# A change to a kernel

A Trainium2 kernel in raw Bass. Each change is traced through the code before it is run; then its result is given, and at the end why.

## The inputs

From the reference program:

~~~python
D_MODEL = 1024
BATCH = 1
SEQ = 1024
DEPTH = 1
N_MIXERS = 3
CONF_CONV_WIDTH = 31
POOL_WINDOWS = (2, 4, 8, 16)
POOL_GROUPS = len(POOL_WINDOWS)
POOL_GROUP_DIM = D_MODEL // POOL_GROUPS
SHORT_CONV_WIDTH = 3
FFN_CONV_WIDTH = 3
D_FF = 2816
RMS_EPS = 1e-6
LN_EPS = 1e-5
N_A = (DEPTH + N_MIXERS - 1) // N_MIXERS
N_B = (DEPTH + N_MIXERS - 2) // N_MIXERS
N_C = (DEPTH + N_MIXERS - 3) // N_MIXERS
GRID_W = 64
CTX_LEN = 256
D_HYENA = 512
HYENA_ORDER = 2
FILTER_EMB = 33
FILTER_WIDTH = 64
FILTER_TARGET = 1e-2
FAST_DECAY_PCT = 0.3
SLOW_DECAY_PCT = 1.5
N_HEADS = 4
HEAD_DIM = 64
D_ATTN = N_HEADS * 2 * HEAD_DIM
ROPE_BASE = 10000.0
Q_BLOCK = 128
D_FF_2 = ((8 * D_MODEL + 3 * 256 - 1) // (3 * 256)) * 256
EPS = 1e-6
OFF_Q = (HYENA_ORDER + 1) * D_HYENA
OFF_K = OFF_Q + D_ATTN
OFF_V = OFF_K + D_ATTN
OFF_G = OFF_V + D_ATTN
N_COLS = OFF_G + 2 * D_MODEL
_drawn_inputs = setup_inputs
def setup_inputs(seed=0):
    out = dict(first_inputs(seed))
    for name, value in second_inputs(seed + 1).items():
        if name != "x":
            out[name + "_2"] = value
    return out
def setup_inputs(seed=0):
    import zlib
    import numpy as np
    out = dict(_drawn_inputs(seed))
    spreads = {}
    factors = {'norm_pre_mix': 3.341,
     'norm_post_mix': 3.104,
     'norm_post_ffn': 3.889,
     'a_pw1_b': 7.538,
     'a_dw_b': 4.524,
     'a_ln_g': 2.956,
     'a_ln_b': 8.0,
     'a_pw2_b': 4.796,
     'f_dw_b': 6.905,
     'b_ada_2': 3.563,
     'g_mix_pre_2': 2.903,
     'g_mix_post_2': 4.299,
     'g_ffn_pre_2': 2.918,
     'g_ffn_post_2': 4.327,
     'hy_conv_b_2': 8.0,
     'hy_f_freq_2': 8.0,
     'lambda_q1_2': 4.681,
     'lambda_k1_2': 55.733,
     'att_subln_g_2': 36.738,
     'lambda_q2_2': 8.0,
     'lambda_k2_2': 8.0}
    for name, (base, spread) in spreads.items():
        noise = np.random.default_rng([zlib.crc32(name.encode()), seed]).standard_normal(out[name].shape)
        drawn = base * np.exp(spread * noise) if base else spread * noise
        out[name] = __import__('jax').numpy.asarray(drawn.astype(out[name].dtype))
    for name, factor in factors.items():
        out[name] = (out[name] * factor).astype(out[name].dtype)
    return out
~~~

## The kernel

This version passes the check below. Parts that the changes do not touch are left out, as marked.

~~~python
import math
from contextlib import ExitStack
import numpy as np
import concourse.bass as bass
from concourse import mybir
F32 = mybir.dt.float32
F32R = mybir.dt.float32r
ALU = mybir.AluOpType
ACT = mybir.ActivationFunctionType
AX = mybir.AxisListType
T = 1024
D = 1024
ND = 8
NCTX = 256
FF = 22
CHUNKS = [range(0, 2)] + [range(a, a + 4) for a in range(2, 22, 4)]
NH = 4
KALL = T + NCTX
TAPS = 31
# ... lines 20 to 48 left out
QT = 8 * NH
# ... lines 50 to 68 left out
    for n, at in enumerate(steps):
# ... lines 70 to 110 left out
    def to(self, name, *key):
        return self._mark(name, key, 1)
    def land(self, name, *key):
        return self._mark(name, key, 16)
    def at(self, name, *key):
        return self.sems.get(STAGE_OF.get(name, name)), (self.known[(name, *key)] if self.sems else 0)
# ... lines 117 to 121 left out
    def wait_ge(self, sem, value):
        if sem is not None and value > self.seen.get(sem.name, 0):
            self.eng.wait_ge(sem, value)
            self.seen[sem.name] = value
class Counted:
    def then_inc(self, sem, by):
        return self
# ... lines 129 to 135 left out
        self.turn, self.next, self.place, self.before, self.last = range(n), 0, {}, {}, {}
    def only(self, *slots):
        self.turn, self.next = slots, 0
    def take(self, key, *free):
        self.put(self.turn[self.next % len(self.turn)], key, *free)
        self.next += 1
# ... lines 142 to 152 left out
        rows, cols = key
# ... lines 154 to 196 left out
            return "conv", i, TAPS - 2, 0 if len(group) == 2 else 512
def attention_turns():
    for n in range(QT + 4):
        hd, qt = n // 8, n % 8
# ... lines 201 to 213 stand in the diff
def pair_slots(s):
    for i in PAIRS[s]:
        for u in range(len(UNITS)):
            yield i, u
def down_steps():
    for c in range(LAST):
        for i in range(ND):
            yield c, i
# ... lines 222 to 245 left out
class Kernel:
# ... lines 247 to 249 left out
        self.W, self.weights = {}, []
        self.acc, self.tmp, self.aux = Ring(3), Ring(NTMP), (Ring(1), Ring(1))
        self.bank, self.half = Ring(4), Ring(6)
# ... lines 253 to 287 left out
    def at(self, *event):
        return self.marks.at(*event)
    def to(self, *event):
        return self.marks.to(*event)
    def land(self, *event):
        return self.marks.land(*event)
    def F(self, s, n=1024, off=0):
        return self.m.mf[:, int(s * SLOT) + off:int(s * SLOT) + off + n]
    def R(self, s, n=1024, off=0):
        return self.m.mr[:, int(s * SLOT) + off:int(s * SLOT) + off + n]
    def V(self, name, i=0, n=1):
        return self.m.vec[:, VOFF[name] + i:VOFF[name] + i + n]
    def COL(self, name, i=0, n=1):
        return self.m.col[name][:, i:i + n]
# ... lines 302 to 310 left out
    def S(self, i):
        return self.m.st[:, 1024 * i:1024 * i + 1024]
# ... lines 313 to 337 left out
        return self.bank.free(kind, jb) if (kind, jb) in self.bank.place else self.acc.free(kind, jb)
    def TMP(self, *key):
        if key[:2] == ("pre", "cx"):
            a = 512 + 256 * (key[2] % 3)
            return self.m.ex[:, a:a + 256]
        i = self.tmp.slot(*key)
        return self.m.tmp[:, SLOT * i:SLOT * i + SLOT]
# ... lines 345 to 385 left out
    def TAPS_OF(self, hl, step):
        return self.R(8 + 4 * hl, 12288).rearrange("p (n c) -> p n c", c=4096)[:, 0::2, 512 * step:512 * step + 512]
    def PM(self, hl):
        return self.R((24, 8)[hl], 4096).rearrange("p (n t c) -> p n t c", t=4, c=512)
    def LU(self):
        return self.F(12, 4096).rearrange("p (n t c) -> p n t c", t=4, c=512)
    def Z(self, hl):
        return self.R((16, 0)[hl], 8192).rearrange("p (n f c) -> p n f c", f=8, c=512)
    def attention_places(self):
        mr, mf, ps = self.m.mr, self.m.mf, self.m.ps
        sets = (8 * SLOT, 8 * SLOT + T + 2 * KALL, 16 * SLOT + EXTRA)
        low = 8 * SLOT + 2 * (T + 2 * KALL)
        ex = sets[2] + T + 2 * KALL
        assert low + KALL <= sets[2] and ex + 3 * KALL <= 24 * SLOT
        at = 28 * SLOT
# ... lines 401 to 406 stand in the diff
        self.SC = [ps[:, 1536 * i:1536 * i + KALL] for i in range(2)]
# ... lines 408 to 413 stand in the diff
        return self.at_[n // 2 % 2]
    def SUM0(self, n):
        return self.COL("l0", 8 * (n // 8 % 2) + n % 8)
    def STAT(self, n, i):
# ... lines 418 to 421 left out
    def weight(self, key, src, cols, split):
        self.W[key] = len(self.weights)
        self.weights.append((src, cols, split))
# ... lines 425 to 443 left out
        half, tmp, n = self.half, self.tmp, NEXT[s][0] if s in NEXT else None
# ... lines 445 to 495 left out
        acc, half, tmp, conv = self.acc, self.half, self.tmp, s == "f"
# ... lines 497 to 532 left out
        acc, half, tmp, d = self.acc, self.half, self.tmp, self.d
# ... lines 534 to 566 left out
    def plan(self):
        d, acc, tmp = self.d, self.acc, self.tmp
# ... lines 569 to 584 left out
        bank = self.bank
# ... lines 586 to 665 left out
        for o in range(2):
# ... lines 667 to 671 left out
            for tt in range(4):
                for w in range(2):
                    self.weight(("idft", o, tt, w), d["idft"][2 * tt + w], 1024, "pool")
                acc.take(("idft", o, tt), ("icopy", o, tt), ("ibut", o, tt, 1))
# ... lines 676 to 678 left out
                else:
                    tmp.take(("it", o, tt), ("ibut", o, tt, 1))
                    tmp.take(("is", o, tt), ("iturn", tt, 1))
                    self.aux_take(("iturn", tt), [("iz", tt, 0)], [("iz", tt, 1)])
        for c in range(4):
# ... lines 684 to 690 stand in the diff
            tmp.put(hd % 2, ("o", hd), ("olo", hd))
        for what in attention_turns():
            self.pt.take(what, *{"w": [("athi", *what[1:])], "cols": [("osum", *what[1:])], "spread": [("omul", *what[1:])]}[what[0]])
        for p in range(QT // 2):
            self.po.take(("po", p), ("store", p))
        for n, nm in enumerate(("hy_up", "att_up")):
# ... lines 697 to 709 left out
def tensor_program(e, k):
    w, m = Held(e), k.m
    ps, aux = m.ps, k.AUX()
    def product(j, kt, x, ready, outs, off=0, before={}):
        wh, wl = k.WH(j), k.WL(j)
# ... lines 715 to 742 left out
    def tile(key, kt, x, ready, before={}):
# ... lines 744 to 765 left out
        bank = k.MOD_ROW(kind, jb)
# ... lines 767 to 786 left out
    def first_columns(jb):
        hold_acc("m", jb)
        w.wait_ge(*k.at("ones", 0))
# ... lines 790 to 794 left out
    def modulation_turn(kind, jb):
# ... lines 796 to 798 left out
        w.wait_ge(*k.at("ident", 0))
# ... lines 800 to 810 left out
    def spread(s, out, roots, ready=None):
        w.wait_ge(*k.at(*(ready or ("rec", s))))
        w.wait_ge(*k.at("ident", 0))
# ... lines 814 to 816 left out
        ins.then_inc(*k.to("spread", s))
# ... lines 818 to 860 left out
    def half_spread(s, h, out, roots):
# ... lines 862 to 865 left out
        ins.then_inc(*k.to("spread", s, h))
# ... lines 867 to 1071 left out
    def turned(f):
        w.wait_ge(*k.at("hy2", f))
        w.wait_ge(*k.at("rev", f))
        w.wait_ge(*k.at("ident", 0))
# ... lines 1076 to 1093 left out
    for n, f in enumerate(W_STEPS):
# ... lines 1095 to 1103 left out
        if f == CX[1]:
            hold_aux("ctx", banks=(0,))
            w.wait_ge(*k.at("cxadd", 1, 3))
            e.matmul(aux[:, 0:256], m.ones[:, :], m.ex[:, 0:256], start=True, stop=True).then_inc(*k.to("ctxmm", 0))
# ... lines 1108 to 1153 left out
    for o in range(2):
# ... lines 1155 to 1158 left out
        for tt in range(4):
# ... lines 1160 to 1162 left out
            if o == 1:
                s = k.TMP("is", o, tt)
                for n in range(2):
                    hold_aux("iturn", tt, banks=(n,))
                    w.wait_ge(*k.at("ibut", o, tt, n))
                    for c in range(4):
                        ins = e.transpose(aux[:, 512 * n + 128 * c:512 * n + 128 * c + 128],
                                          s[:, 512 * n + 128 * c:512 * n + 128 * c + 128], m.ident[:, :])
                    ins.then_inc(*k.to("iturn", tt, n))
    def hold_pt(*key):
        for event in k.pt.free(*key):
            w.wait_ge(*k.at(*event))
# ... lines 1175 to 1186 stand in the diff
        ex = k.e1_at[n % 3]
        w.wait_ge(*k.at("atcomb", n, min(c, 1)))
        hold_pt("w", n, c)
        a, b = CHUNK[c]
        for x in range(a, b):
            ins = e.transpose(k.PT[:, 128 * (x - a):128 * (x - a) + 128], ex[:, 128 * x:128 * x + 128], m.ident[:, :])
        ins.then_inc(*k.to("atturn", n, c))
    def values(p, half, c0, c1):
        hd = p // 4
# ... lines 1196 to 1201 left out
                for event in k.po.free("po", p):
                    w.wait_ge(*k.at(*event))
        for c in range(5 * half + c0, 5 * half + c1):
            ins = e.matmul(k.PO, k.v_at[:, 128 * c:128 * c + 128], k.WEIGHTS(2 * p)[:, c, :], start=c == 0, stop=c == 9)
# ... lines 1206 to 1222 stand in the diff
    hold_aux("att")
    for n in range(QT + 4):
        hd, qt = n // 8, n % 8
        if n < QT:
            scores(n, 0)
        if 2 <= n < QT + 2:
            turn_weights(n - 2, 0)
        if n >= 4:
            values((n - 4) // 2, n % 2, 0, 3)
        if n < QT:
            scores(n, 1)
        if 2 <= n < QT + 2:
            turn_weights(n - 2, 1)
        if n >= 4:
            values((n - 4) // 2, n % 2, 3, 5)
        if 2 <= n < QT + 2:
            turn_weights(n - 2, 2)
        if 0 < hd < NH:
            if qt == 5:
                head_columns(hd - 1)
            if qt == 7:
                head_spread(hd - 1, 0)
        if hd > 1 and qt == 0:
            head_spread(hd - 2, 1)
    def hyena_tile(i):
        tile(("hy_up", i), 4, pairs(lambda kk: 8 + kk, lambda kk: 24 + kk), lambda kk: [("zsh", kk), ("zsl", kk)])
    hyena_tile(0)
    head_columns(NH - 1)
    hyena_tile(1)
    for half in range(2):
        head_spread(NH - 1, half)
# ... lines 1254 to 1286 left out
def scalar_program(e, k):
# ... lines 1288 to 1290 left out
    def split_to(n):
        nonlocal split
        while split < min(n, len(k.weights)):
            j = split
            if k.weights[j][2] in ("dve", "pool"):
                w.wait_ge(*k.at(f"raw{j % RAW}", j))
                for unit in k.half_before[j]:
                    w.wait_ge(*k.at("tile", unit))
                e.copy(k.WH(j), k.RAWT(j)).then_inc(*k.to("whi", j))
            split += 1
# ... lines 1301 to 1304 left out
    def modulation_row(kind, jb):
        nonlocal row_before
        rows = 1 if kind == "m" else 2
        bank = k.MOD_ROW(kind, jb)
# ... lines 1309 to 1311 left out
        e.copy(m.row[0:rows, :], bank[0:rows, 0:512]).then_inc(*k.to("mrow", kind, jb))
# ... lines 1313 to 1316 left out
    def root(s, eps, event, scale=1.0, src=m.ps[:, 3072:3080]):
        w.wait_ge(*k.at(*event))
        e.activation(k.COL("rs", 0, 8), src, ACT.Sqrt, bias=m.eps[eps], scale=scale).then_inc(*k.to("sqrt", *s))
# ... lines 1320 to 1330 left out
    def output_square(s, i, src, event, acc_free):
# ... lines 1332 to 1340 left out
        if s in ("pw2", "w_out") and i < ND - 1:
# ... lines 1342 to 1344 left out
            e.activation(k.TMP(*name), src, ACT.Square, scale=k.COL("gg", i)).then_inc(*k.to("aysq", s, i))
# ... lines 1346 to 1348 left out
    def project(s, out, bias, out_free, acc_free):
        abreast_weights((s, 0))
        for i in range(ND):
# ... lines 1352 to 1358 left out
            else:
                e.copy(out(i), k.ACC(s, i)).then_inc(*k.to("y", s, i))
            output_square(s, i, out(i), ("y", s, i), acc_free)
    def block_end(s, hi, shift, copy_free, after):
# ... lines 1363 to 1371 left out
        e.copy(k.S(0), k.ACC("res", s)).then_inc(*k.to("rcopy", s))
# ... lines 1373 to 1381 left out
    def operand_uppers(s, kks):
        thi, tlo = TPLACES[s][2:]
        for kk in kks:
            for t in (kk + 4, kk):
                w.wait_ge(*k.at("tsum", s, kk, 2))
                w.wait_ge(*k.at(f"st{t}", KEPT_AS[s]))
                e.copy(k.R(thi[t]), k.F(tlo[t])).then_inc(*k.to("thi2", s, t))
    def unit_upper(s, i, u):
        unit = (s + "_up", i, u)
        w.wait_ge(*k.at(*k.unit_ready(s, i, u)))
        for before in k.half_before[unit]:
            w.wait_ge(*k.at("tile", before))
        e.copy(k.WH(unit), k.UNIT(s, i, u)).then_inc(*k.to("whi", unit))
    def u_upper(s, f, slots):
        w.wait_ge(*k.at(f"p2_{f % 4}", s, f))
        w.wait_ge(*k.at(*u_place_free(k, s, f)))
        p = f % URING
        e.copy(k.R(slots[0][p]), k.F(slots[1][p])).then_inc(*k.to("uhi", s, f))
    def hyena(f):
        w.wait_ge(*k.at("tile", k.W["w_in", f]))
        hold_tmp("hy", f)
        e.activation(k.TMP("hy", f), k.ACC("w_in", f), ACT.Identity, bias=k.V("hyb", f),
                     scale=k.V("hyw", 3 * f + 1)).then_inc(*k.to("hy0", f))
# ... lines 1405 to 1414 left out
    def pairs_up(s, slots=None):
# ... lines 1416 to 1424 left out
        def last_tap(i, n):
# ... lines 1426 to 1433 left out
            e.activation(k.TMP("cv", i, n), src, ACT.Identity, bias=k.V("fdb", f), scale=k.V("fdw", 3 * f + 2)).then_inc(*k.to("cvb", i, n))
        def plain_copy(i, n):
            w.wait_ge(*k.at("cols", "xpw2", 0))
            e.copy(k.S(k.copied[i, n]), k.ACC(s + "_up", i, n)).then_inc(*k.to("tcopy", i, n))
# ... lines 1438 to 1564 left out
    def filter_step(s):
        o, step = s // 16, s % 16
        if step < 8:
# ... lines 1568 to 1570 left out
            for n in range(2):
# ... lines 1572 to 1574 left out
                e.copy(k.TAPS_OF(0, step)[:, n, :], k.BANK("taps", o, step, n)).then_inc(*k.to("thi", o, step, n))
# ... lines 1576 to 1580 left out
        e.copy(k.TMP("filt", o, kt, n)[:, 0:512], k.BANK("filt", o, kt, n, 0)).then_inc(*k.to("fcopy", o, kt, n))
# ... lines 1582 to 1586 left out
    for i in range(ND):
# ... lines 1588 to 1590 left out
        e.activation(k.TMP("x1sq", i) if i else k.S(0), k.F(i), ACT.Square).then_inc(*k.to("x1sq", i))
# ... lines 1592 to 1598 left out
    def first_tap(i):
# ... lines 1600 to 1606 left out
        e.activation(dst, k.U(i)[:, TAPS - 1:UW], ACT.Identity, bias=k.V("dwb", i),
                     scale=k.V("dww", TAPS * i + TAPS - 1)).then_inc(*k.to("conv0", i))
    def products(n):
        nonlocal made
        for i, tap in POOL_ORDER[made:made + n]:
# ... lines 1612 to 1617 left out
            e.activation(k.PROD(made), k.U(i)[:, tap:tap + T], ACT.Copy, scale=k.V("dww", TAPS * i + tap)).then_inc(*k.to("gmul", i, tap))
# ... lines 1619 to 1653 left out
    e.activation(k.COL("rs", 0, 8), k.COL("u", 0, 8), ACT.Sqrt, bias=m.eps[LN_EPS]).then_inc(*k.to("sqrt", "ln"))
    w.wait_ge(*k.at("spread", "mean"))
    e.copy(k.S(1), k.ACC("lnmean")).then_inc(*k.to("mean"))
    for i in range(ND):
# ... lines 1658 to 1662 left out
        e.copy(k.R(8 + i), t).then_inc(*k.to("lnhi", i))
# ... lines 1664 to 1668 left out
    def turned(f):
        b0 = aux[:, 0:512].rearrange("p (t c) -> p t c", c=128)
        b1 = aux[:, 512:1024].rearrange("p (t c) -> p t c", c=128)
        if f < 4:
            w.wait_ge(*k.at("turn", f, 0))
            e.copy(k.TMP("rev", f)[:, 512:1024].rearrange("p (t c) -> p t c", c=128), b0).then_inc(*k.to("hyL", f))
# ... lines 1675 to 1679 left out
        else:
            for n, bank in enumerate((b0, b1)):
# ... lines 1682 to 1684 left out
                e.copy(k.LU()[:, n, :, 128 * c:128 * c + 128], bank).then_inc(*k.to("lu", f, n))
    pairs_up("w")
    for n, f in enumerate(range(8)):
# ... lines 1688 to 1694 left out
        e.copy(k.TMP("rev", f)[:, 0:512], t[:, T - 1:511:-1]).then_inc(*k.to("rev", f))
# ... lines 1696 to 1704 left out
    def rotated_upper(f):
        w.wait_ge(*k.at("ropeadd", f))
        hold_tmp("kvhi", f)
        e.copy(k.TMP("kvhi", f).bitcast(F32R), k.TMP("qk", f)).then_inc(*k.to("kvhi", f))
    def context_upper(f):
        if f >= 20:
            w.wait_ge(*k.at("vtc", f))
            e.copy(k.TMP("ctx", f)[:, 256:512], aux[:, 0:256]).then_inc(*k.to("ctxhi", f))
        else:
            e.copy(k.TMP("ctx", f)[:, 256:512].bitcast(F32R), k.ACC("ctx", f)[:, 0:256]).then_inc(*k.to("ctxhi", f))
    for f in range(12, 24):
# ... lines 1716 to 1720 left out
        if which == 2:
            e.copy(t, k.ACC("w_in", f)).then_inc(*k.to("qkc", f))
        else:
            e.activation(t, k.ACC("w_in", f), ACT.Copy, scale=0.125 if which == 0 else 1.0).then_inc(*k.to("qkc", f))
# ... lines 1725 to 1735 left out
        if which == 2:
            e.copy(k.TMP("ctx", f)[:, 0:256], k.ACC("ctx", f)[:, 0:256]).then_inc(*k.to("ctxc", f))
            w.wait_ge(*k.at("vt", f))
            hold_tmp("kvhi", f)
            e.copy(k.TMP("kvhi", f), aux).then_inc(*k.to("kvhi", f))
    for o in range(2):
        for ft in range(8):
            split_to(k.W["dft", o, ft] + 4)
            if (o, ft) == (0, 0):
                context_upper(23)
            w.wait_ge(*k.at("hc", o, ft, 1))
            w.wait_ge(*k.at("tile", k.W["w_in", 23] if o == 0 else k.W["idft", 0, 3, 1]))
# ... lines 1748 to 1754 stand in the diff
            e.copy(t[:, 0:512], k.ACC("idft", o, tt)[:, 0:512]).then_inc(*k.to("icopy", o, tt))
            if o == 0:
                w.wait_ge(*k.at("pmc", tt, 1))
                w.wait_ge(*k.at("tile", k.W["dft", 0, 7]))
                e.copy(k.PM(0)[:, :, tt, :], t.rearrange("p (n c) -> p n c", c=512)).then_inc(*k.to("pmhi", tt))
            else:
                for n in range(2):
                    dst = k.F(24, 4096).rearrange("p (c t) -> p c t", t=T)
                    a0 = T - 1 - 128 * tt
# ... lines 1764 to 1766 left out
                    e.copy(dst, aux[:, 512 * n:512 * n + 512].rearrange("p (c t) -> p c t", t=128)).then_inc(*k.to("iz", tt, n))
    def head_square(hd):
# ... lines 1769 to 1771 left out
        e.activation(k.S(0), k.TMP("o", hd), ACT.Square).then_inc(*k.to("osq", hd))
    def head_root(hd):
        w.wait_ge(*k.at("osum", hd))
        rs = k.COL("rs", 0, 8)
        e.activation(rs, rs, ACT.Sqrt, scale=8.0).then_inc(*k.to("sqrt", "o", hd))
    def head_upper(hd):
        for half in range(2):
            w.wait_ge(*k.at("omul", hd, half))
        e.copy(k.R(hd), k.TMP("o", hd)).then_inc(*k.to("ohi", hd))
    def store(p):
        hd, qt = p // 4, 2 * p % 8
        w.wait_ge(*k.at("values", p, 1))
        hold_tmp("o", hd)
        e.copy(k.TMP("o", hd)[:, 128 * qt:128 * qt + 256], k.PO).then_inc(*k.to("store", p))
    def weights_copy(n, c):
        a, b = CHUNK[c]
        w.wait_ge(*k.at("atturn", n, c))
        if n >= 4:
            w.wait_ge(*k.at("values", n // 2 - 2, 1))
        e.copy(k.WEIGHTS(n)[:, a:b, 128 * (n % 2):128 * (n % 2) + 128],
               k.PT[:, 0:128 * (b - a)].rearrange("p (k q) -> p k q", q=128)).then_inc(*k.to("athi", n, c))
    def exponential(n, i):
# ... lines 1794 to 1799 left out
        e.activation(out, k.SC[i], ACT.Exp, bias=k.STAT(n, i),
                     accum_out=k.STAT(n, 3) if i else k.SUM0(n)).then_inc(*k.to("atexp", n, i))
    for n in range(QT + 4):
        hd, qt = n // 8, n % 8
# ... lines 1804 to 1807 left out
        if n < QT:
            exponential(n, 0)
        if 2 <= n < QT + 2:
# ... lines 1811 to 1813 left out
        if 2 <= n < QT + 2:
            weights_copy(n - 2, 2)
        if 0 < hd < NH:
            if qt == 3:
                head_square(hd - 1)
            if qt == 5:
# ... lines 1820 to 1832 stand in the diff
    head_upper(NH - 1)
    for i in range(ND):
        split_to(k.W["hy_up", i] + 3)
    for i in range(ND):
        split_to(k.W["att_up", i] + 4)
        w.wait_ge(*k.at("mgadd", i))
        e.copy(k.R(k.MIX(i)), k.TMP("mg", i, 1)).then_inc(*k.to("mghi", i))
    mix = ("tile", k.W["att_up", ND - 1])
    project("w_out", lambda i: k.F(i), None, [mix], [("ocols", NH - 1), ("omul", NH - 1, 1)])
    last = ("tile", k.W["w_out", ND - 1])
    block_end("w_out", lambda i: k.R(10 + i), lambda i: k.COL("ada", 24 + i), [("cols", "yw_out", 0)], [last])
# ... lines 1844 to 1846 left out
def vector_program(e, k):
# ... lines 1848 to 1850 left out
    def split_to(n):
        nonlocal split
        while split < min(n, len(k.weights)):
            j = split
            if k.weights[j][2] == "dve":
                w.wait_ge(*k.at("whi", j))
                e.tensor_tensor(k.WL(j), k.RAWT(j), k.WH(j).bitcast(F32), ALU.subtract).then_inc(*k.to("wlo_dve", j))
            elif k.weights[j][2] == "sum":
                modulation_part(j)
            split += 1
# ... lines 1861 to 1889 left out
        cols = k.MOD_TURN(kind, jb)[:, 0:4 * rows].rearrange("p (i r) -> p r i", r=rows)
# ... lines 1891 to 1895 left out
        acc = k.FIRST_SUM(jb)
# ... lines 1897 to 1926 left out
    def scale(s, rs="rs"):
        rs = k.COL(rs, 0, 8)
        w.wait_ge(*k.at("sqrt", *s))
        e.reciprocal(rs, rs).then_inc(*k.to("rec", *s))
    def norm_scale(s, x, x_ready, g, sh, hi, lo, rs, n=1024, after=()):
        for i in range(ND + 1):
# ... lines 1933 to 1938 left out
            if i:
# ... lines 1940 to 1942 left out
                e.scalar_tensor_tensor(out=lo(i - 1), in0=k.TMP("pre", s, i - 1)[:, 0:n], scalar=sh(i - 1),
                                       in1=hi(i - 1).bitcast(F32), op0=ALU.add, op1=ALU.subtract).then_inc(*k.to("prelo", s, i - 1))
    def norm(s, x, x_ready, shift, hi, lo, after=()):
        w.wait_ge(*k.at("spread", s))
# ... lines 1947 to 1985 left out
    def mean_square(s):
# ... lines 1987 to 1989 left out
        e.tensor_tensor(u, r, m.ps[:, 3073:3088:2], ALU.mult).then_inc(*k.to("stat", s, 0))
        w.wait_ge(*k.at("stat", s, 0))
        w.wait_ge(*k.at("cols", "x" + s, 1))
        e.scalar_tensor_tensor(out=u, in0=m.ps[:, 3584:3592], scalar=2.0, in1=u, op0=ALU.mult, op1=ALU.add).then_inc(*k.to("stat", s, 1))
# ... lines 1994 to 1999 left out
    def block_end(s, y, x, x_load, shift, hi, lo, after):
# ... lines 2001 to 2005 left out
        def scaled(i):
            rs = k.S(0) if i else k.ACC("res", s)
            w.wait_ge(*k.at("spread", "y" + s))
# ... lines 2009 to 2041 left out
    def last_chunk(s, y, x, x_load, shift=None, hi=0, lo=0, sum_free=()):
        n = NEXT[s][0] if s in NEXT else None
        def scaled(i, h, a, b):
# ... lines 2045 to 2050 left out
            rs = k.S(0)[:, a:b] if n and h else k.HALF("res", s, h)
# ... lines 2052 to 2137 left out
        both = k.F(tlo[0], 8192).rearrange("p (t k c) -> p k t c", t=2, c=1024)
# ... lines 2139 to 2162 left out
    def hyena(f):
        t, ps = k.TMP("hy", f), k.ACC("w_in", f)
# ... lines 2165 to 2364 left out
    def filter_step(s, row):
# ... lines 2366 to 2395 left out
        te, t3, ps = k.TMP("filt", o, kt, n), k.TMP("filtout", o, kt, n), k.BANK("filt", o, kt, n, 1)
# ... lines 2397 to 2426 left out
    for kp in range(4):
        first_part(2, kp)
        if kp == 1:
            w.wait_ge(*k.at("cols", "x1", 0))
            w.wait_ge(*k.at("sqrt", "n1"))
            e.tensor_copy(k.COL("xx", 0, 8), m.ps[:, 3072:3080]).then_inc(*k.to("xxcopy"))
# ... lines 2433 to 2482 left out
    e.tensor_copy(mean, m.ps[:, 3072:3088:2]).then_inc(*k.to("lnstat", 0))
# ... lines 2484 to 2487 left out
    e.tensor_tensor(u, m.ps[:, 3584:3592], u, ALU.subtract).then_inc(*k.to("lnstat", 2))
# ... lines 2489 to 2491 left out
    for i in range(ND + 1):
        if i < ND:
            w.wait_ge(*k.at("mean"))
            e.tensor_tensor(k.CV(i), k.CV(i), k.S(1), ALU.subtract).then_inc(*k.to("cen", i))
            hold_tmp("ln", i)
            w.wait_ge(*k.at("spread", "ln"))
# ... lines 2498 to 2500 left out
        if i:
            w.wait_ge(*k.at("lnhi", i - 1))
            e.tensor_tensor(k.R(15 + i), k.TMP("ln", i - 1), k.R(7 + i).bitcast(F32), ALU.subtract).then_inc(*k.to("lnlo", i - 1))
# ... lines 2504 to 2516 left out
    def turned(f):
# ... lines 2518 to 2530 left out
        e.tensor_tensor(lo, t.rearrange("p (n t c) -> p n t c", t=4, c=128), hi.bitcast(F32),
                        ALU.subtract).then_inc(*k.to("foldlo", f))
# ... lines 2533 to 2560 left out
    def context_lower(f):
        w.wait_ge(*k.at("ctxhi", f))
        dst = k.TMP("ctx", f)[:, 512:768].bitcast(F32R)
        e.tensor_tensor(dst, k.ACC("ctx", f)[:, 0:256], k.TMP("ctx", f)[:, 256:512], ALU.subtract).then_inc(*k.to("ctxlo", f))
    for n, f in enumerate(W_STEPS):
# ... lines 2566 to 2586 left out
        e.tensor_tensor(t.bitcast(F32R), t, k.TMP("kvhi", f), ALU.subtract).then_inc(*k.to("kvlo", f))
    v2 = lambda ap: ap.rearrange("p (n c) -> p n c", c=512)
    def filtered(o, ft):
        ps, hb = k.ACC("dft", o, ft), k.F(28 + ft % 2)
# ... lines 2591 to 2595 left out
        e.tensor_tensor(v2(t), v2(ps), real, ALU.mult).then_inc(*k.to("hm", o, ft, 0))
        hold_tmp("hs", o, ft)
        e.tensor_tensor(v2(s), v2(ps)[:, ::-1, :], imag, ALU.mult).then_inc(*k.to("hm", o, ft, 1))
        w.wait_ge(*k.at("hm", o, ft, 1))
        for n, op in ((0, ALU.add), (1, ALU.subtract)):
            f = t[:, 512 * n:512 * n + 512]
            e.tensor_tensor(f, f, s[:, 512 * n:512 * n + 512], op).then_inc(*k.to("hc", o, ft, n))
    def filtered_lower(o, ft):
        w.wait_ge(*k.at("zhi", o, ft))
        w.wait_ge(*k.at("hc", o, ft, 1))
        e.tensor_tensor(k.Z(1)[:, :, ft, :], v2(k.TMP("hm", o, ft)), k.Z(0)[:, :, ft, :].bitcast(F32),
                        ALU.subtract).then_inc(*k.to("zlo", o, ft))
    for o in range(2):
        for ft in range(8):
            filtered(o, ft)
            if ft:
                filtered_lower(o, ft - 1)
# ... lines 2613 to 2619 stand in the diff
            for n, op in ((0, ALU.add), (1, ALU.subtract)):
                e.tensor_tensor(s[:, 512 * n:512 * n + 512], t[:, 0:512], ps[:, 512:1024], op).then_inc(*k.to("ibut", o, tt, n))
            if o:
                continue
            w.wait_ge(*k.at("ibut", o, tt, 1))
            w.wait_ge(*k.at("lu", 7, 1))
            e.tensor_tensor(v2(s), v2(s), k.LU()[:, :, tt, :], ALU.mult).then_inc(*k.to("ilu", tt))
            w.wait_ge(*k.at("ilu", tt))
            for n, op in ((0, ALU.add), (1, ALU.subtract)):
                e.tensor_tensor(t[:, 512 * n:512 * n + 512], s[:, 0:512], s[:, 512:1024], op).then_inc(*k.to("pmc", tt, n))
# ... lines 2630 to 2650 stand in the diff
        e.tensor_tensor(k.R(4 + hd), k.TMP("o", hd), k.R(hd).bitcast(F32), ALU.subtract).then_inc(*k.to("olo", hd))
    def maximum(n, i):
        w.wait_ge(*k.at("score", n, i))
        e.tensor_reduce(k.STAT(n, i), k.SC[i], AX.X, ALU.max, negate=True).then_inc(*k.to("atmax", n, i))
    def factor(n):
        for i in range(2):
            w.wait_ge(*k.at("atexp", n, i))
# ... lines 2658 to 2660 left out
    def combine(n, part):
        for i in range(2):
            w.wait_ge(*k.at("atexp", n, i))
        w.wait_ge(*k.at("atneg", n))
        cols = slice(0, 512) if part == 0 else slice(512, KALL)
# ... lines 2666 to 2669 left out
    e.tensor_tensor(k.COL("nlam"), k.COL("lam", 1), k.COL("lam", 0), ALU.subtract).then_inc(*k.to("nlam", 0))
    w.wait_ge(*k.at("nlam", 0))
    e.tensor_scalar(k.COL("nlam"), k.COL("nlam"), -LAM_INIT, None, ALU.add).then_inc(*k.to("nlam", 1))
    e.tensor_scalar(k.COL("sub"), k.V("sub"), 1.0 - LAM_INIT, None, ALU.mult).then_inc(*k.to("subg"))
    w.wait_ge(*k.at("nlam", 1))
    w.wait_ge(*k.at("subg"))
    for n in range(QT + 4):
        hd, qt = n // 8, n % 8
        if n < QT:
            maximum(n, 0)
        if 1 <= n <= QT:
            factor(n - 1)
        if n < QT:
            maximum(n, 1)
# ... lines 2684 to 2689 stand in the diff
            if qt == 6:
                scale(("o", hd - 1))
            if qt == 7:
                head_scale(hd - 1, 0)
        if hd > 1:
            if qt == 0:
                head_scale(hd - 2, 1)
# ... lines 2697 to 2706 stand in the diff
        w.wait_ge(*k.at("tile", k.W["hy_up", i]))
        w.wait_ge(*k.at("gl0", i))
        e.tensor_tensor(k.F(k.MIX(i)), k.ACC("hy_up", i), k.TMP("mg", i, 0), ALU.mult).then_inc(*k.to("mg", i, 0))
    head_sums(NH - 1)
    scale(("o", NH - 1))
    hyena_gate(0)
    for half in range(2):
        head_scale(NH - 1, half)
    hyena_gate(1)
    head_lower(NH - 1)
    for i in range(2, ND):
        hyena_gate(i)
    for i in range(ND + 1):
        if i < ND:
            t = k.TMP("mg", i, 1)
            w.wait_ge(*k.at("tile", k.W["att_up", i]))
            w.wait_ge(*k.at("gl1", i))
            e.tensor_tensor(t, k.ACC("att_up", i), t, ALU.mult).then_inc(*k.to("mg", i, 1))
        if i:
# ... lines 2726 to 2728 left out
            e.tensor_tensor(k.R(19 + i), t, k.R(k.MIX(i - 1)).bitcast(F32), ALU.subtract).then_inc(*k.to("mglo", i - 1))
# ... lines 2730 to 2740 left out
def gpsimd_program(e, k):
    w, m = Held(e), k.m
    split = 0
    def split_to(n):
        nonlocal split
        while split < min(n, len(k.weights)):
            j = split
            if k.weights[j][2] == "pool":
                w.wait_ge(*k.at("whi", j))
                e.tensor_tensor(k.WL(j), k.RAWT(j), k.WH(j).bitcast(F32), ALU.subtract).then_inc(*k.to("wlo_pool", j))
            split += 1
# ... lines 2752 to 2798 left out
        for tt in range(4):
# ... lines 2800 to 2808 left out
def sync_program(e, k):
# ... lines 2810 to 2861 left out
    def load_u(s, f, slots):
# ... lines 2863 to 2867 left out
        e.dma_start(k.F(slots[1][f % URING]), d["u"][f]).then_inc(*k.land(f"p2_{f % 4}", s, f))
# ... lines 2869 to 2887 left out
    def keep_hyena(f):
        w.wait_ge(*k.at("hy2", f))
        e.dma_start(d["part2"][f - 8], k.TMP("hy", f)).then_inc(*k.land(f"p2_{f - 8}", 0))
# ... lines 2891 to 2939 left out
        for half in range(2):
# ... lines 2941 to 2953 left out
    e.dma_start(m.ident[:, :], d["ident"]).then_inc(*k.land("ident", 0))
# ... lines 2955 to 2977 left out
    for half in range(2):
# ... lines 2979 to 2996 left out
    def context(f):
        for n in range(2 if f < 20 else 1):
# ... lines 2999 to 3001 left out
            e.dma_start(dst[:, T:KALL], k.TMP("ctx", f)[:, 256 + 256 * n:512 + 256 * n]).then_inc(*k.land(f"kv{2 + n}", f))
    for f in range(12, 24):
        which, hd = (f - 12) // 4, f % 4
# ... lines 3005 to 3007 left out
        for n in range(2 if which < 2 else 1):
# ... lines 3009 to 3011 left out
            e.dma_start(dst[:, 0:T], k.TMP(("kvhi", "qk")[n], f)).then_inc(*k.land(f"kv{n}", f))
        if which == 1:
            context(f)
    for o in range(2):
# ... lines 3016 to 3023 left out
            if (o, ft) >= (0, 2):
                w.wait_ge(*k.at("hm", *((o, ft - 2) if ft >= 2 else (o - 1, ft + 6)), 1))
            channel(f"hb{ft % 2}")
            e.dma_start(k.F(28 + ft % 2), d["H"][o, ft]).then_inc(*k.land(f"hb{ft % 2}", o, ft))
# ... lines 3028 to 3036 stand in the diff
            both = slice(64 * n, 64 * n + 64)
            e.dma_start(k.q_at[s][both, :].bitcast(F32), d["q"][n, hd][rows, :]).then_inc(*k.land(f"at{s}", u, 3 * n))
            for x in range(2):
                e.dma_start(k.k_at[s][x][both, :].bitcast(F32), d["k"][x, hd][rows, :]).then_inc(*k.land(f"at{s}", u, 3 * n + 1 + x))
    def head_values(hd, half):
        if hd:
            w.wait_ge(*k.at("values", 4 * hd - 1, half))
# ... lines 3044 to 3051 left out
    queries_and_keys(0)
    queries_and_keys(1)
    for c in range(4):
        hold_tmp("z", c)
# ... lines 3056 to 3067 stand in the diff
            head_values(hd, half)
    feed(k.W["hy_up", 0] + RAW)
    for n, nm in enumerate(("hy_up", "att_up")):
        for i in range(ND):
# ... lines 3072 to 3081 left out
    last_chunk("g", lambda i: again(i, k.F(18 + i), "x3"), lambda i: k.F(18 + i), "out")
    for name in DMAS:
        channel(name)
COLS = [("cact", 8), ("cact2", 16), ("lam", 2), ("nlam", 1), ("mod", 48), ("ada", 48), ("adac", 16), ("gm", 8), ("gg", 8),
        ("gc", 8), ("st", 16), ("l0", 16), ("eps", 2), ("sub", 1), ("rs", 8),
# ... lines 3087 to 3093 stand in the diff
    with ExitStack() as ctx:
        def scratch(name, shape):
            return nc.dram_tensor(name, shape, F32, kind="Internal").ap()
        d = dict(dram)
        for n in ("x1", "x2", "x3"):
            d[n] = scratch("sc_" + n, (8, 128, T))
        d["H"] = scratch("sc_H", (2, 8, 128, 1024))
        d["part2"] = scratch("sc_p2", (4, 128, T))
        d["q"] = scratch("sc_q", (2, 4, 128, T))
        d["k"], d["v"] = scratch("sc_k", (2, 4, 128, KALL)), scratch("sc_v", (4, 128, KALL))
        d["gate"] = scratch("sc_gate", (16, 128, T))
        d["u"] = scratch("sc_u", (FF, 128, T))
        m = Mem()
        def sb(name, cols, dt=F32, rows=128):
            return ctx.enter_context(nc.sbuf_tensor(name, [rows, cols], dt))
        m.vec = sb("vec", NVEC)
        m.ident = sb("ident", 128)
        m.ones = sb("ones", 128)
# ... lines 3112 to 3115 left out
        cols = sb("cols", sum(w for _, w in COLS))
# ... lines 3117 to 3122 left out
        m.wh = sb("wh", HL * SLOT, F32R)
        m.wl = sb("wl", HL * SLOT, F32R)
# ... lines 3125 to 3133 left out
        m.ps = ctx.enter_context(nc.psum_tensor("ps", [128, 4096], F32))
# ... lines 3135 to 3166 left out
def constants():
# ... lines 3168 to 3177 left out
    idft = np.stack(pair, 0).transpose(3, 0, 2, 1, 4).reshape(8, 128, 1024)
# ... lines 3179 to 3221 left out
    out["hy_up"], out["att_up"] = tiles(i["w_hy_up_2"][0], range(4), n8), tiles(i["w_att_up_2"][0], range(4), n8)
# ... lines 3223 to 3240 left out
~~~

## The check

Each version is built for the chip and then run in the instruction-level simulator with its race detector on. The run must end, and the outputs must be finite and agree with the reference within bounds. A version can fail by a data race, a semaphore race, a deadlock, NaN or inf, wrong values, a read of memory that it has not written, or a refusal by the build. The simulator fills memory that was never written with NaN and refuses most reads of bytes that still belong to an earlier tile.

## Change 1, to the kernel above

~~~diff
--- before.py
+++ after.py
@@ -201,13 +201,6 @@
         for c in range(3):
             if 2 <= n < QT + 2:
                 yield "w", n - 2, c
-        if 0 < hd < NH:
-            if qt == 5:
-                yield "cols", hd - 1
-            if qt == 7:
-                yield "spread", hd - 1, 0
-        if hd > 1 and qt == 0:
-            yield "spread", hd - 2, 1
     yield "cols", NH - 1
     for c in range(2):
         yield "spread", NH - 1, c
@@ -401,6 +394,8 @@
         assert at + 20 * 256 <= 33 * SLOT
         self.q_at = [mr[:, a:a + T] for a in sets]
         self.k_at = [[mr[:, a + T + KALL * i:a + T + KALL * i + KALL] for i in range(2)] for a in sets]
+        self.q_at.append(self.m.wl[:, 0:T])
+        self.k_at.append([self.m.wh[:, KALL * i:KALL * i + KALL] for i in range(2)])
         self.v_at = mf[:, 33 * SLOT:33 * SLOT + KALL]
         weights = mf[:, at:at + 2560], mf[:, at + 2560:at + 5120]
         self.at_ = [a.rearrange("p (k q) -> p k q", q=256) for a in weights]
@@ -408,6 +403,13 @@
         self.PT, self.PO = ps[:, 3072:3584], ps[:, 3584:3840]
         self.e0_at = [mf[:, ex:ex + KALL], self.m.ex[:, :]]
         self.e1_at = [mf[:, a:a + KALL] for a in (ex + KALL, ex + 2 * KALL, low)]
+    def HEAD_SUMS(self, hd):
+        at = 3072 if hd == NH - 1 else 2816
+        return self.m.ps[:, at:at + 8]
+    def HEAD_SCALES(self, hd):
+        if hd == NH - 1:
+            return self.PT.rearrange("p (n c) -> p n c", c=256)
+        return self.m.ps[:, 1024:4096].rearrange("p (n c) -> p n c", c=1536)[:, :, 256:512]
     def MIX(self, i):
         return (12, 13, 14, 17, 18, 19, 15, 16)[i]
     def WEIGHTS(self, n):
@@ -684,7 +686,7 @@
             tmp.take(("z", c), ("zmul", c))
         acc.only(0, 1, 2)
         for i in range(3):
-            acc.take(("att", i), *[("atexp", QT - 1, n) for n in range(2) if i != 2 - 2 * n])
+            acc.take(("att", i), *[("atexp", QT - 1, n) for n in range(2) if i != 2 - 2 * n], ("omul", NH - 2, 1))
         end = (("store", QT // 2 - 1), ("omul", NH - 1, 1), ("athi", QT - 1, 2))
         self.aux_take(("att",), end, end)
         for hd in range(NH):
@@ -1175,12 +1177,12 @@
     def scores(n, i):
         hd, qt = n // 8, n % 8
         u = 2 * hd + i
-        w.wait_ge(*k.at(f"at{u % 3}", u, 5))
+        w.wait_ge(*k.at(f"at{u % 4}", u, 5))
         if n:
             w.wait_ge(*k.at("atexp", n - 1, i))
         for a, b in ((0, 512), (512, 1024), (1024, 1280)):
             for t in range(2):
-                ins = e.matmul(k.SC[i][:, a:b], k.q_at[u % 3][:, 128 * qt:128 * qt + 128], k.k_at[u % 3][t][:, a:b], start=t == 0,
+                ins = e.matmul(k.SC[i][:, a:b], k.q_at[u % 4][:, 128 * qt:128 * qt + 128], k.k_at[u % 4][t][:, a:b], start=t == 0,
                                stop=t == 1)
         ins.then_inc(*k.to("score", n, i))
     def turn_weights(n, c):
@@ -1206,17 +1208,23 @@
         if c1 == 5:
             ins.then_inc(*k.to("values", p, half))
     def head_columns(hd):
-        hold_pt("cols", hd)
+        if hd == NH - 1:
+            hold_pt("cols", hd)
+        elif hd:
+            w.wait_ge(*k.at("omul", hd - 1, 1))
         w.wait_ge(*k.at("osq", hd))
         for c in range(8):
-            ins = e.matmul(ps[:, 3072 + c:3073 + c], k.S(0)[:, 128 * c:128 * c + 128], m.ones[:, 0:1], start=c == 0, stop=c == 7)
+            ins = e.matmul(k.HEAD_SUMS(hd)[:, c:c + 1], k.S(0)[:, 128 * c:128 * c + 128], m.ones[:, 0:1], start=c == 0, stop=c == 7)
         ins.then_inc(*k.to("ocols", hd))
     def head_spread(hd, half):
-        hold_pt("spread", hd, half)
+        if hd == NH - 1:
+            hold_pt("spread", hd, half)
+        elif half:
+            w.wait_ge(*k.at("omul", hd, 0))
         w.wait_ge(*k.at("rec", "o", hd))
         for c in range(4):
             r = k.COL("rs", 4 * half + c)
-            ins = e.matmul(k.PT[:, 128 * c:128 * c + 128], r.broadcast_to([128, 128]), m.ident[:, :], start=True, stop=True)
+            ins = e.matmul(k.HEAD_SCALES(hd)[:, c // 2, 128 * (c % 2):128 * (c % 2) + 128], r.broadcast_to([128, 128]), m.ident[:, :], start=True, stop=True)
         ins.then_inc(*k.to("ospread", hd, half))
     for i in range(3):
         hold_acc("att", i)
@@ -1748,7 +1756,7 @@
             e.copy(k.Z(0)[:, :, ft, :], k.TMP("hm", o, ft).rearrange("p (n c) -> p n c", c=512)).then_inc(*k.to("zhi", o, ft))
         for tt in range(4):
             for b in range(2):
-                split_to(k.W["idft", o, tt, b] + 3)
+                split_to(min(k.W["idft", o, tt, b] + 3, k.W["hy_up", 0]))
             w.wait_ge(*k.at("tile", k.W["idft", o, tt, 1]))
             hold_tmp("it", o, tt)
             t = k.TMP("it", o, tt)
@@ -1820,13 +1828,13 @@
                 head_root(hd - 1)
         if hd > 1 and qt == 1:
             head_upper(hd - 2)
-        if n == QT + 1:
-            for c in range(4):
-                w.wait_ge(*k.at("score", QT - 1, 1))
-                w.wait_ge(*k.at("zmul", c))
-                e.copy(k.R(8 + c), k.F(24 + c)).then_inc(*k.to("zsh", c))
-        if n == QT + 2:
-            w.wait_ge(*k.at("values", QT // 2 - 2, 1))
+        if n > QT - 8 and n < QT and n % 2:
+            c = (n - QT + 7) // 2
+            w.wait_ge(*k.at("score", QT - 9, 1))
+            w.wait_ge(*k.at("zmul", c))
+            e.copy(k.R(8 + c), k.F(24 + c)).then_inc(*k.to("zsh", c))
+        if n == QT:
+            w.wait_ge(*k.at("score", QT - 1, 1))
             split_to(k.W["hy_up", 0] + 3)
     head_square(NH - 1)
     head_root(NH - 1)
@@ -2613,7 +2621,7 @@
         filtered_lower(o, 7)
         for tt in range(4):
             for b in range(2):
-                split_to(k.W["idft", o, tt, b] + 3)
+                split_to(min(k.W["idft", o, tt, b] + 3, k.W["hy_up", 0]))
             t, s, ps = k.TMP("it", o, tt), k.TMP("is", o, tt), k.ACC("idft", o, tt)
             w.wait_ge(*k.at("icopy", o, tt))
             hold_tmp("is", o, tt)
@@ -2630,21 +2638,24 @@
             w.wait_ge(*k.at("pmhi", tt))
             w.wait_ge(*k.at("pmc", tt, 1))
             e.tensor_tensor(k.PM(1)[:, :, tt, :], v2(t), k.PM(0)[:, :, tt, :].bitcast(F32), ALU.subtract).then_inc(*k.to("pmlo", tt))
-    w.wait_ge(*k.at("iz", 3, 1))
-    for c in range(4):
+    def gated(c):
+        w.wait_ge(*k.at("iz", 3, 1))
         w.wait_ge(*k.at(f"p2_{c}", 1))
         e.tensor_tensor(k.F(24 + c), k.F(24 + c), k.TMP("z", c), ALU.mult).then_inc(*k.to("zmul", c))
+    def gated_lower(c):
+        w.wait_ge(*k.at("zsh", c))
+        e.tensor_tensor(k.R(24 + c), k.F(24 + c), k.R(8 + c).bitcast(F32), ALU.subtract).then_inc(*k.to("zsl", c))
     def head_sums(hd):
         l0, rs = k.COL("l0", 8 * (hd % 2), 8), k.COL("rs", 0, 8)
         e.scalar_tensor_tensor(out=rs, in0=l0, scalar=RMS_EPS / 8, in1=l0, op0=ALU.mult, op1=ALU.mult).then_inc(*k.to("oeps", hd))
         w.wait_ge(*k.at("oeps", hd))
         w.wait_ge(*k.at("ocols", hd))
-        e.tensor_tensor(rs, rs, m.ps[:, 3072:3080], ALU.add).then_inc(*k.to("osum", hd))
+        e.tensor_tensor(rs, rs, k.HEAD_SUMS(hd), ALU.add).then_inc(*k.to("osum", hd))
     def head_scale(hd, half):
-        o = k.TMP("o", hd)[:, 512 * half:512 * half + 512]
+        o = k.TMP("o", hd)[:, 512 * half:512 * half + 512].rearrange("p (n c) -> p n c", c=256)
         w.wait_ge(*k.at("ospread", hd, half))
         w.wait_ge(*k.at("osq", hd))
-        e.scalar_tensor_tensor(out=o, in0=o, scalar=k.COL("sub"), in1=k.PT, op0=ALU.mult, op1=ALU.mult).then_inc(*k.to("omul", hd, half))
+        e.scalar_tensor_tensor(out=o, in0=o, scalar=k.COL("sub"), in1=k.HEAD_SCALES(hd), op0=ALU.mult, op1=ALU.mult).then_inc(*k.to("omul", hd, half))
     def head_lower(hd):
         w.wait_ge(*k.at("ohi", hd))
         w.wait_ge(*k.at("omul", hd, 1))
@@ -2684,6 +2695,11 @@
         if 1 <= n <= QT:
             for part in range(2):
                 combine(n - 1, part)
+        if n < 3:
+            for c in ((0, 1), (2,), (3,))[n]:
+                gated(c)
+        if n > QT - 7 and n < QT + 2 and n % 2 == 0:
+            gated_lower((n - QT + 6) // 2)
         if 0 < hd < NH:
             if qt == 5:
                 head_sums(hd - 1)
@@ -2697,10 +2713,6 @@
             if qt == 1:
                 head_lower(hd - 2)
         if n == QT + 1:
-            for c in range(4):
-                w.wait_ge(*k.at("zsh", c))
-                e.tensor_tensor(k.R(24 + c), k.F(24 + c), k.R(8 + c).bitcast(F32), ALU.subtract).then_inc(*k.to("zsl", c))
-        if n == QT + 2:
             split_to(k.W["hy_up", 0] + 3)
     def hyena_gate(i):
         split_to(k.W["hy_up", i] + 3)
@@ -3028,9 +3040,9 @@
         for tt in range(4):
             feed(k.W["idft", o, tt, 1] + RAW)
     def queries_and_keys(u):
-        hd, i, s = u // 2, u % 2, u % 3
-        if u >= 3:
-            w.wait_ge(*k.at("score", 8 * ((u - 3) // 2) + 7, (u - 3) % 2))
+        hd, i, s = u // 2, u % 2, u % 4
+        if u >= 4:
+            w.wait_ge(*k.at("score", 8 * ((u - 4) // 2) + 7, (u - 4) % 2))
         channel(f"at{s}")
         rows = slice(64 * i, 64 * i + 64)
         for n in range(2):
@@ -3056,12 +3068,13 @@
         channel(f"p2_{c}")
         e.dma_start(k.TMP("z", c), d["part2"][c]).then_inc(*k.land(f"p2_{c}", 1))
     w.wait_ge(*k.at("tile", k.W["idft", 1, 3, 1]))
-    queries_and_keys(2)
     for half in range(2):
         head_values(0, half)
+    queries_and_keys(2)
+    queries_and_keys(3)
     feed(k.W["hy_up", 3])
     for hd in range(1, NH):
-        for u in (2 * hd + 1, 2 * hd + 2):
+        for u in (2 * hd + 2, 2 * hd + 3):
             if u < 2 * NH:
                 queries_and_keys(u)
         for half in range(2):
@@ -3087,7 +3100,7 @@
         ("rn", 8), ("u", 8), ("xx", 8), ("sq", 16), ("dum", 4)]
 DMAS = (["vec", "ident", "dbias", "lam", "fz", "fw1", "fw2", "fs", "fw3", "rope"] + [f"x{i}" for i in range(8)]
         + [f"st{i}" for i in range(8)] + [f"raw{i}" for i in range(RAW)] + [f"first{i}" for i in range(16)] + ["dec0", "dec1", "hst0", "hst1", "cx0", "cx1"]
-        + [f"p2_{i}" for i in range(4)] + ["kv0", "kv1", "gate0", "gate1", "hb0", "hb1", "at0", "at1", "at2", "vl0", "vl1", "kv2", "kv3", "gl0", "gl1"])
+        + [f"p2_{i}" for i in range(4)] + ["kv0", "kv1", "gate0", "gate1", "hb0", "hb1", "at0", "at1", "at2", "at3", "vl0", "vl1", "kv2", "kv3", "gl0", "gl1"])
 class Mem:
     pass
 def build(nc, dram):
~~~

### Trace

1. Hunks in order.
- `attention_turns`: the PT ring loses the middle "cols"/"spread" turns; those of head NH-1 stay.
- `attention_places`: a fourth query/key set in `m.wl[:, 0:1024]` and `m.wh[:, 0:2560]`.
- `HEAD_SUMS`, `HEAD_SCALES`: heads 0 to 2 use PSUM columns 2816:2824, and 1280:1536 with 2816:3072.
- `acc.take(("att", i))`: adds the release event `("omul", 2, 1)`.
- `scores`: modulus 3 becomes 4, semaphores at0 to at3.
- `head_columns`, `head_spread`: new targets; `hold_pt` only for head 3, `omul` waits otherwise.
- Scalar and vector `split_to` capped at `W["hy_up", 0]`.
- Scalar: zsh moved to n = 25, 27, 29, 31; the hy_up split to n = 32.
- Vector: zmul into n = 0..2, zsl into n = 26..32, split at n = 33; 3-D operands in `head_scale`.
- Sync: modulus 4, reordered loads; at3 added to `DMAS`.

2. PT ring. The remaining turns are the "w" chunks, then cols 3 and spread 3. Heads 0 to 2 no longer touch columns 3072:3584, and `hold_pt` is called only for keys still in the ring. Printed calls and ring keys match.

3. Fourth set: whose bytes are wh and wl? They hold split weights. Set 3 is loaded for u=3 after sync waits `("tile", W["idft", 1, 3, 1])`, so the matmuls on the last idft halves are done, and the tensor engine needed their splits first. The caps `min(W + 3, W["hy_up", 0])` keep scalar and vector from splitting hy_up weights early; a pool lower half waits for `whi`, so it follows scalar. The release: scalar at n=32 waits `score(31, 1)`, the last read of u=7, before `split_to(hy_up0 + 3)`; lower halves again follow `whi`. HL and SLOT are left out, so the 2560-column fit is not settled here. Both tensors are F32R, and the DMA bitcasts to F32 as for the other sets.

4. Loads. u=4 waits score(7,0), the last use of u=0; u=5 waits score(7,1); u=6 waits score(15,0); u=7 waits score(15,1). Each matches set u%4. Sync order is 2, 3, 4, 5, values of head 1, 6, 7, values of head 2, values of head 3. The tensor engine needs u=2 and 3 at n=8 and u=4 and 5 at n=16, so no circle appears.

5. Can `feed(k.W["hy_up", 3])` block now that hy_up 0 and 1 are split only at n=32? It would if raw slot reuse needed hy_up 0, that is with RAW=2. With RAW of 3 or more, hy_up 2 needs at most idft(1,3,1), which is split. RAW and `feed` are left out, so this stays a residual hang risk without a finding.

6. Does the early zsh overwrite live keys? It writes R(8..11). Sets 0 and 1 begin at 8*SLOT and 8*SLOT+3584, and R(8..11) may reach both. Their last users are u=4 and u=5, at n=16..23. The wait is `score(23, 1)`, which in the tensor engine's issue order also follows score(23, 0), and matmuls complete in order. Set 2 starts at 16*SLOT+EXTRA, and `low` is 7168 columns past 8*SLOT. Nothing live is hit.

7. zmul and zsl. gated(0) and gated(1) run at n=0, gated(2) at n=1, gated(3) at n=2, each after `iz(3, 1)` and its p2 load. Scalar n=25 makes zsh(0), vector n=26 reads it; scalar n=31 makes zsh(3), vector n=32 reads it. Scalar at n=25 needs nothing from vector n=26. Store waits, if any, on zmul start well after n=2. Order and indices hold.

8. Byte-level lifetimes of the new PSUM columns. SC[0] is 0:1280 and SC[1] is 1536:2816, so 1280:1536 and 2816:3072 are unused by scores. `head_columns(1)` waits `omul(0, 1)`, the last reader of the earlier scales; `head_spread(hd, 0)` waits `rec`, which follows `osum`, the reader of the sums; half 1 waits `omul(hd, 0)`. The later accumulator users wait `omul(2, 1)` through the added release, which is made at n=32, before `hyena_tile(0)`. No bytes overlap without order.

9. Banks. A bank is 512 fp32 columns. SC[1]'s last chunk, 2560:2816, is in bank 5, and so is 2816:3072. SC[0]'s chunk 1024:1280 is in bank 2, and so is 1280:1536. Before the change the small products went to bank 6, apart from the scores. The PSUM page of the Trainium skill states that two engines on one bank and quadrant at once collide even at disjoint columns, and that guarding must be by bank.

10. Question: is anything ordering the bank 5 accesses? Take n=13. The tensor engine issues `scores(13, 1)`, later `turn_weights(11, 2)`, then `head_columns(0)`. Its waits are `osq(0)` only, since hd=0 skips both branches. Meanwhile `maximum(13, 1)` on vector needs only `score(13, 1)` and reads `k.SC[1]`, columns 1536:2816, bank 5 included; then scalar `exponential(13, 1)` reads the same. The tensor engine has no wait on `atmax(13, 1)` or `atexp(13, 1)` before `head_columns(0)` writes 2816:2824. The `atexp` wait comes only in `scores(14, 1)`. Write and reads in bank 5 are unordered.

11. The second instance. At n=15 `head_spread(0, 0)` writes banks 2 and 5 after `rec`, again without `atexp(15, 1)`. Then `head_scale` on vector reads both banks in one instruction, while the tensor engine moves to `scores(16, 0)`, whose wait is `atexp(15, 0)` and no `omul`; its last chunk writes bank 2. Scalar's `exponential` may read bank 5 at the same time too. No printed wait closes the bank 5 accesses, or `scores(16, 0)` against `head_scale(0, 0)` in bank 2.

12. Does sharing the bank also harm accumulation? `head_columns` has `start` at c=0, which clears the bits of bank 5. The score group there was finished by earlier in-order matmuls, and columns c=1..7 then find clear bits and overwrite. The values are right, so only the concurrent access is at fault.

13. Operand legality. `head_scale` has one PSUM tensor input, in1, shaped [128, 2, 256], matching in0 and out. The matmul targets are 128 columns inside one bank. The partition dimension is untouched. All legal.

14. Weighing. Reuse of wh/wl and of R(8..11) closes on `score(31, 1)` and `score(23, 1)`. The hang through `feed` rests on an unseen RAW. The unordered bank sharing is in printed lines, first at n=13 in bank 5 and again in bank 2. It is a conflict between engines at disjoint bytes, so a detector that compares only bytes would let it through; one that works by bank would report it. The forecast is a data race by PSUM bank conflict, first between `head_columns(0)` and the reads of SC[1].

Verdict before the run: it fails with a data race (chance of passing: 36 in 100).

### Result

The version failed with a data race.

~~~text
PsumBankConflict: PSUM bank conflict (core 0): PE WRITE(ps) and the earlier DVE READ(ps) both use PSUM bank 5, partitions 0-31, and nothing orders them: the earlier instruction is DVE instruction #1758 and engine PE is only synchronized with DVE instructions through #1755.
Prior Instruction I-24696 : DVE TensorReduce wait:S[s_attention_pe]>=71 out=[dt.float32@cols_set+172:[[250, 128], [1, 1]]] in=[dt.float32@ps_set+1536:[[4096, 128], [1, 1280]]] op=AluOpType.max axis=AxisListType.X negate=True  update:S[s_attention_dve]++1
Current Instruction I-12205 :  PE Matmult out=[dt.float32@ps_set+2816:[[4096, 128], [1, 1]]] in=[dt.float32@ones_set:[[128, 128], [1, 1]], dt.float32@st_set:[[2048, 128], [1, 128]]] start_tensor_calc=True stop_tensor_calc=False tile_size=(128, 128) tile_position=(0, 0) 
~~~

## Trying a fix

Step 10 found this fault. The current instruction is `head_columns`, writing column 2816; the prior one is the maximum over 1536:2816, DVE #1758, beyond #1755 where PE's knowledge ends. Step 11's banks 2 and 5 accesses share it. Restoring turns in bank 6 orders every reader and writer.

~~~diff
--- before.py
+++ after.py
@@ -202,4 +202,11 @@
             if 2 <= n < QT + 2:
                 yield "w", n - 2, c
+        if 0 < hd < NH:
+            if qt == 5:
+                yield "cols", hd - 1
+            if qt == 7:
+                yield "spread", hd - 1, 0
+        if hd > 1 and qt == 0:
+            yield "spread", hd - 2, 1
     yield "cols", NH - 1
     for c in range(2):
@@ -405,10 +412,7 @@
         self.e1_at = [mf[:, a:a + KALL] for a in (ex + KALL, ex + 2 * KALL, low)]
     def HEAD_SUMS(self, hd):
-        at = 3072 if hd == NH - 1 else 2816
-        return self.m.ps[:, at:at + 8]
+        return self.m.ps[:, 3072:3080]
     def HEAD_SCALES(self, hd):
-        if hd == NH - 1:
-            return self.PT.rearrange("p (n c) -> p n c", c=256)
-        return self.m.ps[:, 1024:4096].rearrange("p (n c) -> p n c", c=1536)[:, :, 256:512]
+        return self.PT.rearrange("p (n c) -> p n c", c=256)
     def MIX(self, i):
         return (12, 13, 14, 17, 18, 19, 15, 16)[i]
@@ -687,5 +691,5 @@
         acc.only(0, 1, 2)
         for i in range(3):
-            acc.take(("att", i), *[("atexp", QT - 1, n) for n in range(2) if i != 2 - 2 * n], ("omul", NH - 2, 1))
+            acc.take(("att", i), *[("atexp", QT - 1, n) for n in range(2) if i != 2 - 2 * n])
         end = (("store", QT // 2 - 1), ("omul", NH - 1, 1), ("athi", QT - 1, 2))
         self.aux_take(("att",), end, end)
@@ -1209,8 +1213,5 @@
             ins.then_inc(*k.to("values", p, half))
     def head_columns(hd):
-        if hd == NH - 1:
-            hold_pt("cols", hd)
-        elif hd:
-            w.wait_ge(*k.at("omul", hd - 1, 1))
+        hold_pt("cols", hd)
         w.wait_ge(*k.at("osq", hd))
         for c in range(8):
@@ -1218,8 +1219,5 @@
         ins.then_inc(*k.to("ocols", hd))
     def head_spread(hd, half):
-        if hd == NH - 1:
-            hold_pt("spread", hd, half)
-        elif half:
-            w.wait_ge(*k.at("omul", hd, 0))
+        hold_pt("spread", hd, half)
         w.wait_ge(*k.at("rec", "o", hd))
         for c in range(4):
~~~

Every head's sums and scales return to bank 6, where `hold_pt` makes each product wait for the last reader of the previous turn, so banks 2 and 5 hold scores alone. The turns are inserted where the tensor engine takes them. The fourth query set, the earlier zsh and zsl, and the capped splits remain; none of their later uses was reached before. A hang through `feed`, with RAW unseen, or a reuse race is the remaining risk. Chance of passing: 77 in 100.

The patched version passed the check.

The pass confirms that the bank 5 conflict is gone. It also clears the wh/wl fit and the `feed` risk in the simulator; the patched version was not run on a chip. This cures the fault rather than quieting the check. It gives up the products' place outside the PT ring, so they again wait their turn among the weight chunks. Dropping the added `omul` release was not tested alone.

## Why change 1 failed

The deciding rule comes from the PSUM page of the Trainium skill: guard by bank and quadrant, since a TensorE write beside a VectorE read there raises an error on trn2 even at disjoint columns. A chip would be harmed if the two overlap in time (not run). Before the change, the products lay in bank 6, apart from the scores, and the `hold_pt` turns ordered them with the weight transposes that share that bank.

The trace in hindsight. The forecast was right, and step 10 decided it. The doubts in steps 3 and 5, about the wh/wl fit and `feed`, rested on left-out lines. The patched version keeps the fourth key set, the `split_to` caps and the moved zsh and zsl, and its pass settles both doubts as far as the check goes. The second instance in step 11, in banks 2 and 5, was not reported, since the run stopped at the first conflict; the patched version no longer has those accesses.

To carry over. When a change moves matmul outputs into spare PSUM columns, divide every column range by the 512-column bank, and for each bank and 32-partition quadrant shared with another engine's operand find the waits that order the two, even where no byte overlaps.
